# A change to a kernel

A Trainium2 kernel in raw Bass. Each change is traced through the code before it is run; then its result is given, and at the end why.

## The inputs

From the reference program:

~~~python
D_MODEL = 1024
BATCH = 1
SEQ = 1024
DEPTH = 2
GRID_W = 64
CTX_LEN = 256
ROPE_BASE = 10000.0
A_HEADS = 4
A_DQK = D_MODEL // (8 * A_HEADS)
A_DV = 2 * A_DQK
A_WIDTH = A_HEADS * A_DV
A_QK = A_HEADS * 2 * A_DQK
Q_BLOCK = 128
B_HEADS = 4
B_DK = D_MODEL // (4 * B_HEADS)
B_DV = D_MODEL // (4 * B_HEADS)
B_WIDTH = B_HEADS * B_DV
B_QK = B_HEADS * B_DK
RET_CHUNK = 128
RET_LOG_GAMMA = tuple(math.log(1.0 - 2.0 ** (-5 - h)) for h in range(B_HEADS))
C_GROUPS = 4
C_WIDTH = D_MODEL // 4
C_GW = C_WIDTH // C_GROUPS
POOL_WINDOWS = (2, 4, 8, 16)
D_WIDTH = D_MODEL // 4
CONV_K = 31
MIX_WIDTH = A_WIDTH + B_WIDTH + C_WIDTH + D_WIDTH
D_FF = ((8 * D_MODEL + 3 * 256 - 1) // (3 * 256)) * 256
COL_SIZES = (A_QK, A_WIDTH, B_QK, B_WIDTH, A_QK, B_QK, B_WIDTH, B_WIDTH, C_WIDTH, 2 * D_WIDTH)
CTX_COLS = A_QK + A_WIDTH + B_QK + B_WIDTH
IN_COLS = sum(COL_SIZES)
kernel_name = 'hybrid_diffusion_parallel_groups'
_drawn_inputs = setup_inputs
def setup_inputs(seed: int = 0) -> dict:
    key = jax.random.key(seed)
    ks = jax.random.split(key, 28)
    L, D = DEPTH, D_MODEL
    def nrm(k, shape, s):
        return jax.random.normal(k, shape, jnp.float32) * s
    def gain(k, shape):
        return 1.0 + 0.1 * jax.random.normal(k, shape, jnp.float32)
    return {
        'x': nrm(ks[0], (BATCH, SEQ, D), 1.0),
        'c': nrm(ks[1], (BATCH, D), 1.0),
        'ctx': nrm(ks[2], (BATCH, CTX_LEN, D), 1.0),
        'c_ctx': nrm(ks[3], (D,), 1.0),
        'w_ada': nrm(ks[4], (L, D, 6 * D), 0.5 * D ** -0.5),
        'b_ada': nrm(ks[5], (L, 6 * D), 0.02),
        'g_pre_mix': gain(ks[6], (L, D)),
        'g_post_mix': gain(ks[7], (L, D)),
        'g_pre_ffn': gain(ks[8], (L, D)),
        'g_post_ffn': gain(ks[9], (L, D)),
        'w_in': nrm(ks[10], (L, D, IN_COLS), D ** -0.5),
        'w_out': nrm(ks[11], (L, MIX_WIDTH, D), MIX_WIDTH ** -0.5),
        'lam_q1': nrm(ks[12], (L, A_DQK), 0.1),
        'lam_k1': nrm(ks[13], (L, A_DQK), 0.1),
        'lam_q2': nrm(ks[14], (L, A_DQK), 0.1),
        'lam_k2': nrm(ks[15], (L, A_DQK), 0.1),
        'g_subln': gain(ks[16], (L, A_DV)),
        'w_pool': nrm(ks[17], (L, C_GROUPS, C_GW, C_GW), C_GW ** -0.5),
        's_pool': 0.5 + 0.1 * jax.random.normal(ks[18], (L, C_WIDTH), jnp.float32),
        'conv_w': nrm(ks[19], (L, CONV_K, 1, D_WIDTH), CONV_K ** -0.5),
        'conv_b': nrm(ks[20], (L, D_WIDTH), 0.02),
        'conv_ln_g': gain(ks[21], (L, D_WIDTH)),
        'conv_ln_b': nrm(ks[22], (L, D_WIDTH), 0.02),
        'w_conv_out': nrm(ks[23], (L, D_WIDTH, D_WIDTH), D_WIDTH ** -0.5),
        'w_ffn_gate': nrm(ks[24], (L, D, D_FF), D ** -0.5),
        'w_ffn_up': nrm(ks[25], (L, D, D_FF), D ** -0.5),
        'w_ffn_down': nrm(ks[26], (L, D_FF, D), D_FF ** -0.5),
    }
def setup_inputs(seed=0):
    import zlib
    import numpy as np
    out = dict(_drawn_inputs(seed))
    spreads = {}
    factors = {'lam_q1': 26.857,
     'lam_k1': 5.361,
     'lam_q2': 8.0,
     'lam_k2': 200.0,
     'conv_b': 8.0,
     'conv_ln_g': 2.724,
     'conv_ln_b': 35.899,
     'g_subln': 3.816,
     's_pool': 3.522}
    for name, (base, spread) in spreads.items():
        noise = np.random.default_rng([zlib.crc32(name.encode()), seed]).standard_normal(out[name].shape)
        drawn = base * np.exp(spread * noise) if base else spread * noise
        out[name] = jnp.asarray(drawn.astype(out[name].dtype))
    for name, factor in factors.items():
        out[name] = (out[name] * factor).astype(out[name].dtype)
    return out
~~~

## The kernel

This version passes the check below. Parts that the changes do not touch are left out, as marked.

~~~python
import math
from contextlib import ExitStack
import numpy as np
import concourse.bass as bass
from concourse import mybir
ALU = mybir.AluOpType
ACT = mybir.ActivationFunctionType
AX = mybir.AxisListType
F32 = mybir.dt.float32
F16 = mybir.dt.float16
P = 128
D = 1024
KD = D // P
LAYERS = 2
CTX, LAT = 256, 1024
TOK = CTX + LAT
NTILE = TOK // P
# ... lines 18 to 22 left out
HA, DQ, DV = 4, 32, 64
HB, DK = 4, 64
TAPS, HALF = 31, 15
PADW = HALF + CTX + HALF + LAT + HALF
SEG = ((HALF, 0, CTX), (2 * HALF + CTX, CTX, LAT))
WS, XS = 64.0, 16.0
UNS = 1.0 / (WS * XS)
H, U, G, Y = 0, 8, 16, 24
# ... lines 31 to 43 left out
def spans(t0):
    return [(a, min(a + 512, TOK)) for a in range(t0, TOK, 512)]
class Chain:
    def __init__(self, eng, s):
        self.eng, self.s, self.base, self.k = eng, s, 0, 0
    def link(self, ins):
        ins.then_inc(self.s, 1)
        self.k += 1
        self.eng.wait_ge(self.s, self.base + self.k)
    def enter(self, r, per):
        self.outer = self.base + self.k
        self.base, self.k = self.outer + r * per, 0
    def leave(self, n, per):
        assert self.k == per, (self.k, per)
        self.base, self.k = self.outer + n * per, 0
def build(nc, a, out):
    with ExitStack() as ctx:
        def sb(name, shape, dt=F32):
            return ctx.enter_context(nc.sbuf_tensor(name, shape, dt))
        def sem(name):
            return ctx.enter_context(nc.semaphore(name))
        R = sb("R", [P, 32, TOK])
        X = sb("X", [P, 4 * PADW])
        stage = sb("stage", [P, 2, KD, P])
        whi = sb("whi", [P, 2, KD, P], F16)
        wlo = sb("wlo", [P, 2, KD, P], F16)
        ident = sb("ident", [P, P])
        ones = sb("ones", [P, P])
        perm = sb("perm", [P, P])
        blockm = sb("blockm", [P, P])
# ... lines 74 to 92 stand in the diff
        def hl(row, part, c0, c1):
            return R16[:, row, part * TOK + c0:part * TOK + c1]
        def hlr(row, n, part, c0, w):
            return R16[:, row:row + n, bass.ds(part * TOK + c0, w)]
        def slot(s, t0=0):
            return PSF[:, 1536 * s:1536 * s + TOK - t0]
        def sm(l, k, i=0, n=1):
            at = SM_AT[k][0] + i
            return small[:, l, at:at + n]
# ... lines 102 to 108 left out
        Vst = X[:, 0:NTILE * 256].bitcast(F16).rearrange("p (t h x e) -> p t h x e", t=NTILE, h=HA, x=2)
# ... lines 110 to 113 left out
        Kst = R16[:, G:G + 4, :].rearrange("p r t -> p (r t)").rearrange("p (h t) -> p h t", h=8)
        Qst = R16[:, G + 4:G + 8, :].rearrange("p r t -> p (r t)").rearrange("p (h t) -> p h t", h=8)
        RB = R[:, 18:20, :].rearrange("p r t -> p (r t)")
        dmask = RB[:, 0:1024].rearrange("p (d h c) -> p d h c", d=2, h=HB)
        pmask = RB[:, 1024:2048].rearrange("p (d h c) -> p d h c", d=2, h=HB)
        ysum = RB[:, 2048:2560]
# ... lines 120 to 127 stand in the diff
        PER_LAYER = dict(
            cd_tab=64, pads_zero=1, glu=2, conv=TAPS * 4, pooled=2, pool_ps=6, pool_hi=6, pool_done=6,
            mean_ps=1, centered=2, cd_sq=2, var_ps=1, ln_root=1, zed=2, zed_tanh=2, silu=2, pw_ps=6, pw_hi=6, pw_done=6,
# ... lines 131 to 133 left out
            sc_ps=NTILE, masked=NTILE, y_ps=NTILE, y_mid=NTILE, y_sq=NTILE, y_var=NTILE, y_pow=NTILE, y_norm=NTILE,
            yt_ps=NTILE, yb_sum=NTILE, yb_hi=NTILE, yb_done=NTILE,
# ... lines 136 to 149 stand in the diff
        def unit0(l, stage, part=0):
            at = l * LAYER_UNITS
            if stage == "in":
                return at
            at += NIN
            if stage == "out":
                return at
            at += KD
            for q in range(part):
                at += 2 * FPARTS[q] + KD
            return at if stage == "gu" else at + 2 * FPARTS[part]
# ... lines 161 to 173 left out
        def first_tok(l):
            return CTX if l == LAYERS - 1 else 0
        def segs(l):
            return SEG[1:] if first_tok(l) else SEG
        def streams(t0):
            return [(0, CTX, TOK)] if t0 else [(1, 0, CTX), (0, CTX, TOK)]
        def attend_runs(l):
            runs = [("l", CT, NTILE - CT, NTILE)]
# ... lines 182 to 187 stand in the diff
            if n > 2 * start + 2:
                with eng.Fori(start, n // 2 - 1) as r:
                    for j in range(2):
                        body(2 * r + j, j, r)
            for j in range(2):
# ... lines 193 to 215 stand in the diff
                    for j in range(2):
                        sp.dma_start(stage[:, j, 0:K, :], src[j]).then_inc(w_landed[j], 16)
                    start = 1
                if start == n // 2:
                    return
                with sp.Fori(start, n // 2) as r:
                    for j in range(2):
                        sp.wait_ge(S["w_lo"], 2 * r + (u0 + j - 1))
                        sp.dma_start(stage[:, j, 0:K, :], src[bass.ds(2 * r + j, 1)].rearrange("a p k m -> p (a k) m")
# ... lines 225 to 231 stand in the diff
                    sp.dma_start(R[:, Y + j, :], a["cnt"][j]).then_inc(S["cd_tab"], 16)
                sp.dma_start(SW[:, :], a["swb"][l]).then_inc(S["cd_tab"], 16)
                sp.dma_start(perm[:, :], a["permB"]).then_inc(S["cd_tab"], 16)
                ahead = CD_UNITS + B_UNITS + 2
                stream(unit0(l, "in") + 2, ahead - 2, KD, a["w_in"][l][2:ahead])
                sp.wait_ge(S["silu"], at("silu", l) + 2)
                for j in range(2):
                    sp.dma_start(xrow(2 + j), a["ropeB"][j]).then_inc(S["b_tab"], 16)
                sp.wait_ge(S["tr_ps"], at("tr_ps", l) + NTILE)
                sp.dma_start(RB[:, 0:1024], a["dmask"]).then_inc(S["d_tab"], 16)
                sp.wait_ge(S["yb_done"], at("yb_done", l) + NTILE - first_tok(l) // P)
                for j in range(2):
                    sp.dma_start(xrow(2 + j), a["ropeA"][j]).then_inc(S["a_tab"], 16)
# ... lines 245 to 251 stand in the diff
                    stream(unit0(l, "down", q), KD, nf, a[f"w_down{q}"][l])
                    f0 += nf
            for d in range(KD):
                sp.wait_ge(S["h_rows"], 2 * KD * LAYERS - KD + d + 1)
                sp.dma_start(out[d], R[:, H + d, CTX:TOK]).then_inc(S["out_done"], 16)
            sp.wait_ge(S["out_done"], 16 * KD)
        @block.tensor
        def _(pe):
            mm = nc.tensor.matmul
            def gemm_unit(u, j, K, row0, t0):
# ... lines 262 to 270 left out
                last.then_inc(S["units"], 1)
            def gemm(u0, n, K, row0, t0):
                pairs(pe, n, lambda i, j, r: gemm_unit(i + u0, j, K, row0, t0), start=int(u0 == 0))
            def sum_rows(inst, t0):
                pe.wait_ge(S["sq_used"], KD * (inst + 1))
                for c0, c1 in spans(t0):
                    last = mm(slot(0, t0)[:, c0 - t0:c1 - t0], ones[:, :], xrow(0)[:, c0:c1], start=True, stop=True)
                last.then_inc(S["sumsq"], 1)
            def attend(l, run, t_first, nt, nk):
# ... lines 280 to 359 stand in the diff
                u0 = unit0(l, "in")
                pe.wait_ge(S["u_done"], 2 * KD * l + KD)
                pe.wait_ge(S["root"], 4 * l + 1)
                gemm(u0, CD_UNITS, KD, U, t0)
# ... lines 364 to 451 left out
                def retained_out(t):
# ... lines 453 to 461 left out
                    for dr in range(2):
                        for q in range(2):
                            st = T[:, 512 + (t % 2) * 256 + q * P:512 + (t % 2) * 256 + (q + 1) * P] if dr == 0 \
# ... lines 465 to 491 left out
                def rotate_and_stack(i):
# ... lines 493 to 503 left out
                    def stack(c):
# ... lines 505 to 507 left out
                        for j in range(4):
# ... lines 509 to 511 left out
                            for x in range(2):
                                col = 192 + 32 * x if key else 64 * x
# ... lines 514 to 558 left out
        def _(act):
            A = nc.scalar.activation
# ... lines 561 to 566 left out
            def units(u0, n, evac):
# ... lines 568 to 595 left out
            def attend(l, run, t_first, nt, nk):
                s = lambda n: S[f"{n}_{run}{l}"]
                groups = key_groups(nk)
                NG, keys = len(groups), nk * P
                def exps(r, h, c):
                    n = 4 * r + h
                    act.wait_ge(s("nbias"), 2 * n + (c + 1))
                    if not (isinstance(r, int) and n < 2):
# ... lines 604 to 644 stand in the diff
            act.wait_ge(S["lam_dots"], 1)
            A(lamv[:, 4:8], lamv[:, 0:4], ACT.Exp).then_inc(S["lam_exp"], 1)
            act.wait_ge(S["h_in"], 16 * KD)
            for d in range(KD):
                if d >= 2:
                    act.wait_ge(S["sq_used"], d - 1)
                A(xrow(2 + d % 2), R[:, H + d, :], ACT.Square).then_inc(S["sq_ready"], 1)
# ... lines 652 to 662 stand in the diff
                    for p0, c0, n in segs(l):
                        last = A(dst[:, p0:p0 + n], slot(j, t0)[:, c0 - t0:c0 - t0 + n], kind,
# ... lines 665 to 722 left out
                def stack_out(i):
                    ch = spans(tr[i])
                    done = sum(len(spans(tr[x])) for x in range(i))
                    dst = Kst if i < 2 else Qst
# ... lines 727 to 740 left out
                for t in range(NTILE):
                    act.wait_ge(S["vt_ps"], at("vt_ps", l) + t + 1)
                    A(Vst[:, t, :, 0, :], PS[:, 6 + t % 2, 0:256].rearrange("p (h e) -> p h e", h=HA),
                      ACT.Copy).then_inc(S["vt_hi"], 1)
                for run, t_first, nt, nk in attend_runs(l):
                    attend(l, run, t_first, nt, nk)
                def out_evac(i, j, r):
                    act.wait_ge(S["sq_used"], i + (KD * (4 * l + 1) - 1))
                    A(xrow(2 + j)[:, t0:], slot(j, t0), ACT.Square, scale=UNS).then_inc(S["sq_ready"], 1)
                    A(R[:, bass.ds(U + i, 1), t0:], slot(j, t0), ACT.Copy, scale=UNS).then_inc(S["slot_free"], 1)
                units(unit0(l, "out"), KD, out_evac)
# ... lines 752 to 757 stand in the diff
                    def ffn_evac(i, j, r):
                        if j == 0:
                            act.wait_ge(S["slot_free"], i + (unit0(l, "gu", q) - 1))
                            A(xrow(1)[:, t0:], slot(0, t0), ACT.Tanh, scale=UNS * 0.5).then_inc(S["g_tanh"], 1)
                        else:
                            act.wait_ge(S["slot_free"], i + (unit0(l, "gu", q) + 1))
                            A(hlr(G + r, 1, 0, t0, TOK - t0) if isinstance(r, int) else
                              R16[:, bass.ds(G + r, 1), t0:TOK], xrow(3)[:, t0:], ACT.Copy).then_inc(S["ffn_hi"], 1)
# ... lines 766 to 780 left out
        def _(dve):
            TS, TT, STT = nc.vector.tensor_scalar, nc.vector.tensor_tensor, nc.vector.scalar_tensor_tensor
            RED = nc.vector.tensor_reduce
# ... lines 784 to 788 left out
            def units(u0, n, evac, wait=True):
# ... lines 790 to 830 left out
            def attend(l, run, t_first, nt, nk):
                s = lambda n: S[f"{n}_{run}{l}"]
                groups = key_groups(nk)
                NG, keys = len(groups), nk * P
                def maxima(r, h, c):
                    n = 4 * r + h
                    dve.wait_ge(s("scores"), 2 * n + (c + 1))
                    own.link(RED(smax[:, h % 2, c:c + 1], slot(c)[:, 0:keys], AX.X, ALU.max))
                    if not (isinstance(r, int) and n < 2):
# ... lines 840 to 851 stand in the diff
                    d1, d2 = den[:, h % 2, 0:1], den[:, h % 2, 1:2]
# ... lines 853 to 907 stand in the diff
            RED(lamv[:, 0:4], T[:, 256:384].rearrange("p (m e) -> p m e", m=4), AX.X, ALU.add).then_inc(S["lam_dots"], 1)
            dve.wait_ge(S["c_tanh"], 1)
            cs = csil[:, :, :].rearrange("p k s -> p (k s)")
            own.link(STT(cs, T[:, 768:784], 1.0, cs, ALU.add, ALU.mult))
            TS(cs, cs, 0.5, None, ALU.mult).then_inc(S["csil"], 1)
            dve.wait_ge(S["lam_exp"], 1)
            dve.wait_ge(S["lam_dots"], 1)
# ... lines 915 to 917 left out
            own.link(TT(lamv[:, 14:16], s2[:, :, 0], s2[:, :, 1], ALU.max))
            for l in range(LAYERS):
                own.link(TS(lamv[:, 10 + l:11 + l], lamv[:, 8 + l:9 + l], -1.0, -LAM_INIT[l], ALU.mult, ALU.add))
                own.link(TS(sm(l, "g_sub"), sm(l, "g_sub"), XS * (1.0 - LAM_INIT[l]), None, ALU.mult))
# ... lines 922 to 944 stand in the diff
                u0 = unit0(l, "in")
                scale_rows(l, 0, 0)
# ... lines 947 to 958 left out
                def tap(n):
                    for x, (j, (p0, c0, w)) in enumerate(lanes):
                        acc = R[:, Y + 6 + j, c0:c0 + w]
                        wv = small[:, l, bass.ds(SM_AT["conv_w"][0] + j * TAPS + n, 1)]
                        src = Xpad[:, j, bass.ds(p0 - HALF + n, w)]
# ... lines 964 to 1104 left out
                def rotate(i):
# ... lines 1106 to 1108 left out
                    def turn(c):
                        c0, c1 = ch[c]
                        w = c1 - c0
                        dve.wait_ge(S["perm_ps"], at("perm_ps", l) + done + c + 1)
                        TT(T[:, 0:w], PS[:, 6, 0:w], xrow(3)[:, c0:c1], ALU.mult)
                        own.link(TT(row[:, c0:c1], row[:, c0:c1], xrow(2)[:, c0:c1], ALU.mult))
                        if done + c:
                            dve.wait_ge(S["rot_lo"], at("rot_lo", l) + done + c)
                        TT(T[:, 512:512 + w], row[:, c0:c1], T[:, 0:w], ALU.add).then_inc(S["rot"], 1)
                        dve.wait_ge(S["rot_hi"], at("rot_hi", l) + done + c + 1)
                        TT(hl(Y + i % 2, 0, 2 * c0 + w, 2 * c0 + 2 * w), T[:, 512:512 + w],
                           hl(Y + i % 2, 0, 2 * c0, 2 * c0 + w), ALU.subtract).then_inc(S["rot_lo"], 1)
# ... lines 1121 to 1127 left out
                for t in range(NTILE):
                    dve.wait_ge(S["vt_hi"], at("vt_hi", l) + t + 1)
                    TT(Vst[:, t, :, 1, :], PS[:, 6 + t % 2, 0:256].rearrange("p (h e) -> p h e", h=HA),
# ... lines 1131 to 1136 stand in the diff
                inverse_root(4 * l + 2, t0)
                scale_rows(l, 1, t0)
                done = 0
                for q, nf in enumerate(FPARTS):
                    def ffn_evac(i, j, r):
                        if j == 0:
                            dve.wait_ge(S["g_tanh"], at("g_tanh", l) + r + (done + 1))
                            STT(xrow(2)[:, t0:], xrow(1)[:, t0:], 1.0, slot(0, t0), ALU.add, ALU.mult).then_inc(S["slot_free"], 1)
# ... lines 1145 to 1165 left out
        def _(pool):
            TT = nc.gpsimd.tensor_tensor
# ... lines 1168 to 1184 left out
            for l in range(LAYERS):
# ... lines 1186 to 1198 left out
                for j in range(2):
                    pool.wait_ge(S["slot_free"], u0 + 1 + j)
                    src = Gpad[:, 2 + j, :]
# ... lines 1202 to 1226 left out
def _tables():
    f = np.float32
    tok = np.arange(LAT)
    row, col = (tok // 64).astype(f), (tok % 64).astype(f)
# ... lines 1231 to 1253 left out
    rtab = np.zeros((P, 18))
# ... lines 1255 to 1265 left out
        for n, c0 in ((CTX, 0), (LAT, CTX)):
# ... lines 1267 to 1269 left out
    blockm = np.kron(np.eye(2), np.ones((64, 64)))
# ... lines 1271 to 1321 left out
~~~

## The check

Each version is built for the chip and then run in the instruction-level simulator with its race detector on. The run must end, and the outputs must be finite and agree with the reference within bounds. A version can fail by a data race, a semaphore race, a deadlock, NaN or inf, wrong values, a read of memory that it has not written, or a refusal by the build. The simulator fills memory that was never written with NaN and refuses most reads of bytes that still belong to an earlier tile. The race detector takes semaphore waits and drains, with what follows from them, as order. Queue order serves between TensorE's matmuls and transposes, except in the row-tile case below; on another engine it does not order a compute instruction's write after an earlier compute instruction's read, whatever the distance. It also counts as data races, when nothing orders them, two engines on one PSUM bank and 32-partition quadrant, reads included; two matmuls from different row tiles of one tiling mode into one bank and quadrant; and two Pool instructions in which different Q7 cores both read or both write the same 16 partitions, the cores being counted from each operand's start partition. A wait on an engine's compute instruction covers its earlier compute instructions. Most reads of SBUF or PSUM bytes last written under another tensor's name are refused, padding included.

## Change 1, to the kernel above

~~~diff
--- before.py
+++ after.py
@@ -74,19 +74,20 @@
         SW = sb("SW", [P, 768])
         T = sb("T", [P, 1024])
         small = sb("small", [P, LAYERS, SM_W])
-        rtab = sb("rtab", [P, 18])
         vec = sb("vec", [P, LAYERS, 3, 2, 2, KD])
         csil = sb("csil", [P, KD, 2])
-        lamv = sb("lamv", [P, 16])
-        tiny = sb("tiny", [P, 36])
+        bada = sb("bada", [P, 48])
+        tiny = sb("tiny", [P, 44])
+        lamv = tiny[:, 8:24]
+        rtab = tiny[:, 26:44]
         nhalf = tiny[:, 0:1]
         epsv = tiny[:, 1:3]
         smax = tiny[:, 4:8].rearrange("p (b c) -> p b c", b=2)
         nbias = tiny[:, 8:12].rearrange("p (b c) -> p b c", b=2)
         den = tiny[:, 12:16].rearrange("p (b c) -> p b c", b=2)
-        beta = tiny[:, 16:18]
-        rl = tiny[:, 20:24]
+        beta = tiny[:, 24:26]
         st8 = sb("st8", [P, 4, 8])
+        rl, rinv = st8[:, 3, 0:4], st8[:, 3, 4:8]
         PS = ctx.enter_context(nc.psum_tensor("PS", [P, 8, 512], F32))
         R16 = R[:, :, :].rearrange("p r t -> p (r t)").bitcast(F16).rearrange("p (r t) -> p r t", r=32)
         PSF = PS[:, :, :].rearrange("p b t -> p (b t)")
@@ -120,8 +121,8 @@
         P1 = [R[:, U + i, :] for i in range(2)]
         P2 = [R[:, U + 2 + i, :] for i in range(2)]
         Wt = [R[:, U + 4 + i, :] for i in range(2)]
-        WTb = R16[:, U + 6, 0:2048].rearrange("p (b x c) -> p b x c", b=2, x=2)
-        AO = R[:, U + 7, 0:1024].rearrange("p (i h e) -> p i h e", i=4, h=HA)
+        WTb = [R16[:, U + 6, c0:c0 + 2 * w].rearrange("p (x c) -> p x c", x=2) for c0, w in ((0, 512), (1024, 512), (2048, 256))]
+        AO = R[:, U + 7, 0:768].rearrange("p (i h e) -> p i h e", i=3, h=HA)
         cross = rtab[:, 0:8]
         wend = rtab[:, 8:16]
         g128 = rtab[:, 16:18]
@@ -136,14 +137,15 @@
             a_tab=64, perm_ps=12, rot=12, rot_hi=12, rot_lo=12, stk_ps=48, stk_done=48,
             vt_ps=NTILE, vt_hi=NTILE, vt_done=NTILE, g_tanh=NF, ffn_hi=NF, ffn_lo=NF)
         S = {n: sem(n) for n in
-             ("consts smalls csil c_tanh lam_dots lam_exp ada_used vec_ready small_const w_hi w_lo units "
+             ("consts smalls b_ada csil c_tanh lam_dots lam_exp ada_used vec_ready small_const w_hi w_lo units "
               "slot_free act_own dve_own pool_own h_in out_done sq_ready sq_used sumsq root u_scaled u_hi u_done h_rows").split()}
         S |= {n: sem(n) for n in PER_LAYER}
         ada_landed = [sem(f"ada_landed{i}") for i in range(8)]
         w_landed = [sem(f"w_landed{j}") for j in range(2)]
+        ring_landed = [sem(f"ring_landed{j}") for j in range(3)]
         for l in range(LAYERS):
             for run in (("c", "l") if l < LAYERS - 1 else ("l",)):
-                for n in "scores nbias exps w wt_ps wt_hi wt_lo pv o_lo o_sum o_var o_pow o_norm ot_ps ot_hi ot_done".split():
+                for n in "scores nbias exps w wt_ps wt_hi wt_lo pv o_sum o_var o_pow o_norm ot_ps ot_hi ot_done".split():
                     S[f"{n}_{run}{l}"] = sem(f"{n}_{run}_{l}")
         def at(name, l):
             return PER_LAYER[name] * l
@@ -182,6 +184,18 @@
             return runs if first_tok(l) else [("c", 0, CT, CT)] + runs
         def key_groups(nk):
             return [(g, min(4, nk - g)) for g in range(0, nk, 4)]
+        def turned(p, w):
+            return PS[:, 6, 0:w] if p < 2 else PSF[:, 1536 + TOK:1536 + TOK + w]
+        def back(r, h, n):
+            return (r, h - n) if h >= n else (r - 1, HA + h - n)
+        ADA_FIRST = 2 * KD
+        ADA_PER = (6, 4)
+        ADA_SLOTS = (3, 2)
+        ADA_COL = 7 * 512 + HA * DV
+        ADA_STEPS = ({0: (0, 1), 2: (2, 3), 3: (4, 5)}, {0: (0,), 2: (1, 2), 3: (3,)})
+        ring = [X[:, 2560:3584], X[:, 3584:4608], T[:, :]]
+        def ada0(l):
+            return ADA_FIRST + sum(ADA_PER[:l]) * (LAT // P)
         def pairs(eng, n, body, start=0):
             for i in range(2 * start):
                 body(i, i, 0)
@@ -193,23 +207,18 @@
                 body(n - 2 + j, j, n // 2 - 1)
         @block.sync
         def _(sp):
-            for name, dst in (("ident", ident), ("ones", ones), ("blockm", blockm), ("rtab", rtab)):
-                sp.dma_start(dst[:, :], a[name]).then_inc(S["consts"], 16)
             sp.dma_start(small[:, :, :], a["small"]).then_inc(S["smalls"], 16)
             sp.dma_start(csil[:, :, :], a["c2"]).then_inc(S["smalls"], 16)
             sp.dma_start(T[:, 0:256], a["lam"]).then_inc(S["smalls"], 16)
-            sp.dma_start(R[:, Y + 7, 0:LAYERS * 48], a["b_ada"]).then_inc(S["smalls"], 16)
-            def ada_slot(i):
-                return R[:, G + i, 0:1024].rearrange("p (k m) -> p k m", k=KD)
-            for i in range(8):
-                sp.dma_start(ada_slot(i), a["w_ada"][i]).then_inc(ada_landed[i], 16)
+            sp.dma_start(bada[:, 0:ADA_FIRST], a["b_ada"][:, 0:ADA_FIRST]).then_inc(S["b_ada"], 16)
+            sp.dma_start(ones[:, :], a["ones"]).then_inc(S["smalls"], 16)
             for d in range(KD):
                 sp.dma_start(R[:, H + d, :], a["x"][d]).then_inc(S["h_in"], 16)
-            with sp.Fori(1, LAYERS * 6) as r:
-                for i in range(8):
-                    sp.wait_ge(S["ada_used"], 8 * r + (i - 7))
-                    sp.dma_start(ada_slot(i), a["w_ada"][bass.ds(8 * r + i, 1)].rearrange("a p k m -> p (a k) m")
-                                 ).then_inc(ada_landed[i], 16)
+            for i in range(ADA_FIRST):
+                sp.dma_start(R[:, G + i, 0:1024].rearrange("p (k m) -> p k m", k=KD), a["w_ada"][i]
+                             ).then_inc(ada_landed[i % 8], 16)
+            for name, dst in (("ident", ident), ("blockm", blockm), ("rtab", rtab)):
+                sp.dma_start(dst[:, :], a[name]).then_inc(S["consts"], 16)
             def stream(u0, n, K, src):
                 start = 0
                 if u0 == 0:
@@ -225,7 +234,9 @@
                                      ).then_inc(w_landed[j], 16)
             for l in range(LAYERS):
                 stream(unit0(l, "in"), 2, KD, a["w_in"][l][0:2])
-                if l:
+                if l == 0:
+                    sp.wait_ge(S["ada_used"], ADA_FIRST)
+                else:
                     sp.wait_ge(S["h_rows"], 2 * KD * l)
                     sp.wait_ge(S["stk_ps"], at("stk_ps", l-1) + 4 * 2 * (len(spans(0)) + len(spans(first_tok(l - 1)))))
                 for j in range(2):
@@ -245,7 +256,19 @@
                 sp.dma_start(SW[:, 0:704], a["stk"]).then_inc(S["a_tab"], 16)
                 sp.dma_start(perm[:, :], a["permA"]).then_inc(S["a_tab"], 16)
                 stream(unit0(l, "in") + ahead, NIN - ahead, KD, a["w_in"][l][ahead:NIN])
-                stream(unit0(l, "out"), KD, KD, a["w_out"][l])
+                stream(unit0(l, "out"), 2, KD, a["w_out"][l][0:2])
+                sp.wait_ge(S["rot_lo"], at("rot_lo", l) + 2 * (len(spans(0)) + len(spans(first_tok(l)))))
+                sp.wait_ge(S["vec_ready"], l + 1)
+                n_ada = ADA_PER[l] * (LAT // P)
+                sp.dma_start(bada[:, 0:n_ada], a["b_ada"][:, ada0(l):ada0(l) + n_ada]).then_inc(S["b_ada"], 16)
+                with sp.Fori(0, LAT // P) as r:
+                    for i in range(ADA_PER[l]):
+                        j = i % ADA_SLOTS[l]
+                        sp.wait_ge(S["ada_used"], ADA_PER[l] * r + (ada0(l) + i - ADA_SLOTS[l] + 1))
+                        sp.dma_start(ring[j].rearrange("p (k m) -> p k m", k=KD),
+                                     a["w_ada"][bass.ds(ADA_PER[l] * r + (ada0(l) + i), 1)].rearrange("a p k m -> p (a k) m")
+                                     ).then_inc(ring_landed[j], 16)
+                stream(unit0(l, "out") + 2, KD - 2, KD, a["w_out"][l][2:KD])
                 f0 = 0
                 for q, nf in enumerate(FPARTS):
                     stream(unit0(l, "gu", q), 2 * nf, KD, a["w_gu"][l][2 * f0:2 * (f0 + nf)])
@@ -280,80 +303,105 @@
                 s = lambda n: S[f"{n}_{run}{l}"]
                 groups = key_groups(nk)
                 NG, keys = len(groups), nk * P
-                def scores(r, h):
+                def scores(r, h, c):
                     n = 4 * r + h
-                    for c in range(2):
-                        if not (isinstance(r, int) and n == 0):
-                            pe.wait_ge(s("exps"), 2 * n + (c - 1))
-                        for k0 in range(0, keys, 512):
-                            k1 = min(k0 + 512, keys)
-                            last = mm(slot(c)[:, k0:k1], Qst[:, 2 * h + c, bass.ds((t_first + r) * P, P)],
-                                      Kst[:, 2 * h + c, k0:k1], start=True, stop=True)
-                        last.then_inc(s("scores"), 1)
-                def mix(r, h):
+                    if not (isinstance(r, int) and n == 0):
+                        pe.wait_ge(s("exps"), 2 * n + (c - 1))
+                    if c and NG == 3 and not (isinstance(r, int) and n < 2):
+                        pe.wait_ge(s("wt_lo"), NG * n - NG)
+                    for k0 in range(0, keys, 512):
+                        k1 = min(k0 + 512, keys)
+                        last = mm(slot(c)[:, k0:k1], Qst[:, 2 * h + c, bass.ds((t_first + r) * P, P)],
+                                  Kst[:, 2 * h + c, k0:k1], start=True, stop=True)
+                    last.then_inc(s("scores"), 1)
+                def turn(r, h, p):
                     n = 4 * r + h
-                    def turn(g):
-                        k0, m = groups[g]
-                        if g == 0:
-                            pe.wait_ge(s("w"), n + 1)
-                        if not (isinstance(r, int) and NG * n + g == 0):
-                            pe.wait_ge(s("wt_lo"), NG * n + g)
-                        for i in range(m):
-                            last = nc.tensor.transpose(PS[:, 6, i * P:(i + 1) * P],
-                                                       Wt[h % 2][:, (k0 + i) * P:(k0 + i + 1) * P], ident[:, :])
-                        last.then_inc(s("wt_ps"), 1)
-                    def values(g):
-                        k0, m = groups[g]
-                        pe.wait_ge(s("wt_lo"), NG * n + (g + 1))
-                        if g == 0 and h == 0 and not (isinstance(r, int) and r == 0):
-                            pe.wait_ge(s("o_sum"), r)
-                        for i in range(m):
-                            for x in range(2):
-                                last = mm(PS[:, 7, h * P:(h + 1) * P],
-                                          WTb[:, (NG * h + g) % 2, x, i * P:(i + 1) * P],
-                                          Vst[:, k0 + i, h, :, :],
-                                          start=(k0 + i == 0 and x == 0), stop=(k0 + i == nk - 1 and x == 1))
-                        last.then_inc(s("pv"), 1)
-                    if h == 1 and not (isinstance(r, int) and r == 0):
-                        pe.wait_ge(s("ot_done"), r)
-                    for g in range(NG):
-                        turn(g)
-                        if g:
-                            values(g - 1)
-                    values(NG - 1)
+                    k0, m = groups[p]
+                    if p == 0:
+                        pe.wait_ge(s("w"), n + 1)
+                    if p == 2:
+                        pe.wait_ge(s("exps"), 2 * n + 4 if not (isinstance(r, int) and n == 4 * nt - 1) else 2 * n + 2)
+                    elif not (isinstance(r, int) and n == 0 and p == 0):
+                        pe.wait_ge(s("wt_lo"), NG * n + p)
+                    o = turned(p, m * P)
+                    for i in range(m):
+                        last = nc.tensor.transpose(o[:, i * P:(i + 1) * P],
+                                                   Wt[h % 2][:, (k0 + i) * P:(k0 + i + 1) * P], ident[:, :])
+                    last.then_inc(s("wt_ps"), 1)
+                def values(r, h, p):
+                    n = 4 * r + h
+                    k0, m = groups[p]
+                    pe.wait_ge(s("wt_lo"), NG * n + (p + 1))
+                    if p == 0 and h == 0 and not (isinstance(r, int) and r == 0):
+                        pe.wait_ge(s("o_sum"), r)
+                    for i in range(m):
+                        for q, (x, v) in enumerate(((0, 0), (0, 1), (1, 0))):
+                            last = mm(PS[:, 7, h * DV:(h + 1) * DV], WTb[p][:, x, i * P:(i + 1) * P],
+                                      Vst[:, k0 + i, h, v, :],
+                                      start=(k0 + i == 0 and q == 0), stop=(p == NG - 1 and i == m - 1 and q == 2))
+                    last.then_inc(s("pv"), 1)
+                def modulation(r, h):
+                    if run != "l":
+                        return
+                    for i in ADA_STEPS[l].get(h, ()):
+                        j = i % ADA_SLOTS[l]
+                        pe.wait_ge(ring_landed[j], 32 * r + (2 * (LAT // P) * 16 * l + 16 * (i // ADA_SLOTS[l] + 1)))
+                        for k in range(KD):
+                            last = mm(PSF[:, bass.ds(2 * ADA_PER[l] * r + (ADA_COL + 2 * i), 2)],
+                                      ring[j][:, k * P:(k + 1) * P], csil[:, k, :], start=(k == 0), stop=(k == KD - 1))
+                        last.then_inc(S["ada_used"], 1)
                 def turn_out(r):
                     pe.wait_ge(s("o_norm"), r + 1)
-                    if not (isinstance(r, int) and r == nt - 1):
-                        pe.wait_ge(s("wt_lo"), NG * (4 * r + 5))
                     for j in range(2):
                         last = nc.tensor.transpose(PS[:, 6, j * P:(j + 1) * P],
-                                                   AO[:, 3, :, :].rearrange("p h e -> p (h e)")[:, j * P:(j + 1) * P],
+                                                   AO[:, 2, :, :].rearrange("p h e -> p (h e)")[:, j * P:(j + 1) * P],
                                                    ident[:, :])
                     last.then_inc(s("ot_ps"), 1)
-                def tile(r, first=False):
+                def finish(r, h):
+                    for p in range(1, NG):
+                        turn(r, h, p)
+                    for p in range(min(NG, 2)):
+                        values(r, h, p)
+                def tile(r, first=False, last=False):
                     for h in range(HA):
-                        scores(r, h)
-                        if h:
-                            mix(r, h - 1)
-                            if h == 1 and not first:
-                                turn_out(r - 1)
-                        elif not first:
-                            mix(r - 1, HA - 1)
+                        two = h >= 2 or not first
+                        if two:
+                            finish(*back(r, h, 2))
+                        scores(r, h, 1)
+                        if two and NG == 3:
+                            values(*back(r, h, 2), 2)
+                        if h == 2 and not first:
+                            turn_out(r - 1)
+                        if h or not first:
+                            if h == 2 and not first:
+                                pe.wait_ge(s("ot_done"), r)
+                            turn(*back(r, h, 1), 0)
+                        if h < HA - 1 or not last:
+                            scores(*((r, h + 1) if h < HA - 1 else (r + 1, 0)), 0)
+                        modulation(r, h)
+                scores(0, 0, 0)
                 tile(0, first=True)
-                with pe.Fori(1, nt) as r:
-                    tile(r)
-                mix(nt - 1, HA - 1)
+                if nt > 2:
+                    with pe.Fori(1, nt - 1) as r:
+                        tile(r)
+                tile(nt - 1, last=True)
+                for h in (HA - 2, HA - 1):
+                    if h == HA - 1:
+                        turn(nt - 1, h, 0)
+                    finish(nt - 1, h)
+                    if NG == 3:
+                        values(nt - 1, h, 2)
                 turn_out(nt - 1)
+            pe.wait_ge(S["smalls"], 64)
+            sum_rows(0, 0)
             pe.wait_ge(S["csil"], 1)
-            with pe.Fori(0, LAYERS * 6) as r:
-                for i in range(8):
-                    pe.wait_ge(ada_landed[i], 16 * r + 16)
-                    for k in range(KD):
-                        last = mm(PSF[:, bass.ds(16 * r + (3072 + 2 * i), 2)], R[:, G + i, k * P:(k + 1) * P],
-                                  csil[:, k, :], start=(k == 0), stop=(k == KD - 1))
-                    last.then_inc(S["ada_used"], 1)
-            pe.wait_ge(S["consts"], 64)
-            sum_rows(0, 0)
+            for i in range(ADA_FIRST):
+                pe.wait_ge(ada_landed[i % 8], 32)
+                for k in range(KD):
+                    last = mm(PSF[:, 3072 + 2 * i:3074 + 2 * i], R[:, G + i, k * P:(k + 1) * P],
+                              csil[:, k, :], start=(k == 0), stop=(k == KD - 1))
+                last.then_inc(S["ada_used"], 1)
+            pe.wait_ge(S["consts"], 48)
             for l in range(LAYERS):
                 t0 = first_tok(l)
                 sp0 = spans(t0)
@@ -604,41 +652,35 @@
                         act.wait_ge(s("w"), n - 1)
                     A((P1, P2)[c][h % 2][:, 0:keys], slot(c)[:, 0:keys], ACT.Exp, scale=SCORE,
                       bias=nbias[:, h % 2, c:c + 1], accum_out=den[:, h % 2, c:c + 1]).then_inc(s("exps"), 1)
-                def wt_hi(r, h, g):
+                def wt_hi(r, h, p):
                     n = 4 * r + h
-                    w = groups[g][1] * P
-                    act.wait_ge(s("wt_ps"), NG * n + (g + 1))
-                    if not (isinstance(r, int) and NG * n + g < 2):
-                        act.wait_ge(s("pv"), NG * n + (g - 1))
-                    A(WTb[:, (NG * h + g) % 2, 0, 0:w], PS[:, 6, 0:w], ACT.Copy).then_inc(s("wt_hi"), 1)
-                def o_lo(r):
-                    act.wait_ge(s("pv"), NG * (4 * r + 4))
-                    A(AO[:, 0, :, :], PS[:, 7, :].rearrange("p (h e) -> p h e", h=HA)[:, :, DV:2 * DV],
-                      ACT.Copy).then_inc(s("o_lo"), 1)
+                    w = groups[p][1] * P
+                    act.wait_ge(s("wt_ps"), NG * n + (p + 1))
+                    if not (isinstance(r, int) and n == 0):
+                        act.wait_ge(s("pv"), NG * n + (p + 1 - NG))
+                    A(WTb[p][:, 0, 0:w], turned(p, w), ACT.Copy).then_inc(s("wt_hi"), 1)
                 def out_hi(r):
                     act.wait_ge(s("ot_ps"), r + 1)
                     A(hlr(Y, 2, 0, (t_first + r) * P, P), PS[:, 6, 0:256].rearrange("p (j t) -> p j t", j=2),
                       ACT.Copy, scale=sm(l, "g_sub")).then_inc(s("ot_hi"), 1)
                 def tile(r, first=False):
                     for h in range(HA):
-                        rr, hh = (r, h - 1) if h else (r - 1, HA - 1)
+                        if h >= 2 or not first:
+                            for p in range(1, NG):
+                                wt_hi(*back(r, h, 2), p)
                         exps(r, h, 0)
+                        if h == 2 and not first:
+                            out_hi(r - 1)
                         if h or not first:
-                            wt_hi(rr, hh, 0)
+                            wt_hi(*back(r, h, 1), 0)
                         exps(r, h, 1)
-                        if h or not first:
-                            for g in range(1, NG):
-                                wt_hi(rr, hh, g)
-                            if h == 0:
-                                o_lo(r - 1)
-                            if h == 1 and not first:
-                                out_hi(r - 1)
                 tile(0, first=True)
                 with act.Fori(1, nt) as r:
                     tile(r)
-                for g in range(NG):
-                    wt_hi(nt - 1, HA - 1, g)
-                o_lo(nt - 1)
+                for p in range(1, NG):
+                    wt_hi(nt - 1, HA - 2, p)
+                for p in range(NG):
+                    wt_hi(nt - 1, HA - 1, p)
                 out_hi(nt - 1)
             act.wait_ge(S["smalls"], 64)
             A(T[:, 768:784], csil[:, :, :].rearrange("p k s -> p (k s)"), ACT.Tanh, scale=0.5).then_inc(S["c_tanh"], 1)
@@ -652,11 +694,11 @@
             act.wait_ge(S["small_const"], 3)
             root(0, 0)
             hi_part(0, 0, UK[0])
-            act.wait_ge(S["vec_ready"], 1)
             for l in range(LAYERS):
                 t0 = first_tok(l)
                 sp0 = spans(t0)
                 u0 = unit0(l, "in")
+                act.wait_ge(S["vec_ready"], l + 1)
                 modulate(l, 0, t0 * 0)
                 def cd_evac(i, j, r):
                     kind, dst = ((ACT.Copy, Gpad[:, 2 + j, :]), (ACT.Tanh, Gpad[:, j, :]), (ACT.Copy, Xpad[:, j, :]))[r]
@@ -752,6 +794,7 @@
                 root(4 * l + 1, t0)
                 squares_of_h(4 * l + 2, t0, 2 * KD * l)
                 root(4 * l + 2, t0)
+                act.wait_ge(S["vec_ready"], l + 2)
                 modulate(l, 1, t0)
                 done = 0
                 for q, nf in enumerate(FPARTS):
@@ -840,12 +883,11 @@
                         dve.wait_ge(s("exps"), 2 * n + (c - 3))
                     TS(nbias[:, h % 2, c:c + 1], smax[:, h % 2, c:c + 1], -SCORE, lamv[:, 12 + l:13 + l] if c == 0 else None,
                        ALU.mult, ALU.add if c == 0 else ALU.bypass).then_inc(s("nbias"), 1)
-                def wt_lo(r, h, g):
+                def wt_lo(r, h, p):
                     n = 4 * r + h
-                    w = groups[g][1] * P
-                    dve.wait_ge(s("wt_hi"), NG * n + (g + 1))
-                    TT(WTb[:, (NG * h + g) % 2, 1, 0:w], PS[:, 6, 0:w], WTb[:, (NG * h + g) % 2, 0, 0:w],
-                       ALU.subtract).then_inc(s("wt_lo"), 1)
+                    w = groups[p][1] * P
+                    dve.wait_ge(s("wt_hi"), NG * n + (p + 1))
+                    TT(WTb[p][:, 1, 0:w], turned(p, w), WTb[p][:, 0, 0:w], ALU.subtract).then_inc(s("wt_lo"), 1)
                 def combine(r, h):
                     n = 4 * r + h
                     dve.wait_ge(s("exps"), 2 * n + 2)
@@ -853,55 +895,81 @@
                     TS(rl[:, h:h + 1], d1, XS, None, ALU.mult)
                     own.link(nc.vector.reciprocal(beta[:, 1:2], d2))
                     own.link(STT(beta[:, 0:1], d1, lamv[:, 10 + l:11 + l], beta[:, 1:2], ALU.mult, ALU.mult))
+                    if not (isinstance(r, int) and n < 2):
+                        dve.wait_ge(s("wt_ps"), NG * n - NG)
                     STT(Wt[h % 2][:, 0:keys], P2[h % 2][:, 0:keys], beta[:, 0:1], P1[h % 2][:, 0:keys],
                         ALU.mult, ALU.add).then_inc(s("w"), 1)
+                    if h == HA - 1:
+                        own.link(nc.vector.reciprocal(rinv[:, :], rl[:, :]))
                 def out_sum(r):
-                    dve.wait_ge(s("o_lo"), r + 1)
-                    O = PS[:, 7, :].rearrange("p (h e) -> p h e", h=HA)[:, :, 0:DV]
-                    TT(AO[:, 1, :, :], O, AO[:, 0, :, :], ALU.add).then_inc(s("o_sum"), 1)
+                    dve.wait_ge(s("pv"), NG * (4 * r + 4))
+                    TT(AO[:, 0, :, :], PS[:, 7, 0:256].rearrange("p (h e) -> p h e", h=HA),
+                       rinv[:, :].rearrange("p (h e) -> p h e", e=1).to_broadcast([P, HA, DV]), ALU.mult).then_inc(s("o_sum"), 1)
                     dve.wait_ge(s("o_sum"), r + 1)
-                    own.link(nc.vector.reciprocal(rl[:, :], rl[:, :]))
-                    own.link(TT(AO[:, 1, :, :], AO[:, 1, :, :], rl[:, :].rearrange("p (h e) -> p h e", e=1).to_broadcast([P, HA, DV]), ALU.mult))
-                    own.link(TT(AO[:, 2, :, :], AO[:, 1, :, :], AO[:, 1, :, :], ALU.mult))
-                    own.link(RED(st8[:, 0, 0:4], AO[:, 2, :, :], AX.X, ALU.add))
+                    own.link(TT(AO[:, 1, :, :], AO[:, 0, :, :], AO[:, 0, :, :], ALU.mult))
+                    own.link(RED(st8[:, 0, 0:4], AO[:, 1, :, :], AX.X, ALU.add))
                     TS(st8[:, 1, 0:4], st8[:, 0, 0:4], 1.0 / DV, 1e-5, ALU.mult, ALU.add).then_inc(s("o_var"), 1)
                 def out_norm(r):
                     dve.wait_ge(s("o_pow"), r + 1)
-                    TT(AO[:, 3, :, :], AO[:, 1, :, :], st8[:, 2, 0:4].rearrange("p (h e) -> p h e", e=1).to_broadcast([P, HA, DV]),
+                    if not (isinstance(r, int) and r == 0):
+                        dve.wait_ge(s("ot_ps"), r)
+                    TT(AO[:, 2, :, :], AO[:, 0, :, :], st8[:, 2, 0:4].rearrange("p (h e) -> p h e", e=1).to_broadcast([P, HA, DV]),
                        ALU.mult).then_inc(s("o_norm"), 1)
                 def out_lo(r):
                     dve.wait_ge(s("ot_hi"), r + 1)
                     STT(hlr(Y, 2, 1, (t_first + r) * P, P), PS[:, 6, 0:256].rearrange("p (j t) -> p j t", j=2),
                         sm(l, "g_sub"), hlr(Y, 2, 0, (t_first + r) * P, P), ALU.mult, ALU.subtract).then_inc(s("ot_done"), 1)
                 def tile(r, first=False):
-                    per = 22 if first else 26
                     for h in range(HA):
-                        rr, hh = (r, h - 1) if h else (r - 1, HA - 1)
                         maxima(r, h, 0)
-                        if h == 1 and not first:
+                        if h >= 2 or not first:
+                            for p in range(1, NG):
+                                wt_lo(*back(r, h, 2), p)
+                        if h == 2 and not first:
                             out_norm(r - 1)
                         if h or not first:
-                            wt_lo(rr, hh, 0)
+                            combine(*back(r, h, 1))
+                        if h == 2 and not first:
+                            out_lo(r - 1)
                         maxima(r, h, 1)
+                        if h == 1 and not first:
+                            out_sum(r - 1)
                         if h or not first:
-                            for g in range(1, NG):
-                                wt_lo(rr, hh, g)
-                            if h == 0:
-                                out_sum(r - 1)
-                            if h == 1 and not first:
-                                out_lo(r - 1)
-                        combine(r, h)
-                per = 4 * 4 + 4
+                            wt_lo(*back(r, h, 1), 0)
+                per = 8 + 8 + 1 + 2
                 tile(0, first=True)
                 with dve.Fori(1, nt) as r:
                     own.enter(r - 1, per)
                     tile(r)
                 own.leave(nt - 1, per)
-                for g in range(NG):
-                    wt_lo(nt - 1, HA - 1, g)
+                for p in range(1, NG):
+                    wt_lo(nt - 1, HA - 2, p)
+                combine(nt - 1, HA - 1)
+                for p in range(NG):
+                    wt_lo(nt - 1, HA - 1, p)
                 out_sum(nt - 1)
                 out_norm(nt - 1)
                 out_lo(nt - 1)
+            def modulation(group, first, n, col):
+                dve.wait_ge(S["ada_used"], first + n)
+                dve.wait_ge(S["b_ada"], 16 * group + 16)
+                mod = T[:, 384:384 + 2 * n]
+                own.link(TT(mod.rearrange("p (m s) -> p m s", s=2), PSF[:, col:col + 2 * n].rearrange("p (m s) -> p m s", s=2),
+                            bada[:, 0:n].rearrange("p (m s) -> p m s", s=1).to_broadcast([P, n, 2]), ALU.add))
+                for b in range(n // KD):
+                    l, m = divmod(first // KD + b, 6)
+                    norm, kind = divmod(m, 3)
+                    src = mod[:, 2 * KD * b:2 * KD * (b + 1)].rearrange("p (d s) -> p s d", s=2)
+                    gain = sm(l, "g_post" if kind == 2 else "g_pre", KD * norm, KD).rearrange(
+                        "p (s d) -> p s d", s=1).to_broadcast([P, 2, KD])
+                    if kind == 0:
+                        last = TS(vec[:, l, 1, norm], src, XS, None, ALU.mult)
+                    elif kind == 1:
+                        own.link(STT(vec[:, l, 0, norm], src, 1.0, gain, ALU.add, ALU.mult))
+                        last = TS(vec[:, l, 0, norm], vec[:, l, 0, norm], XS, None, ALU.mult)
+                    else:
+                        last = TT(vec[:, l, 2, norm], src, gain, ALU.mult)
+                last.then_inc(S["vec_ready"], 1)
             dve.wait_ge(S["smalls"], 64)
             lamq = T[:, 0:256].rearrange("p (m x e) -> p m x e", m=4, x=2)
             own.link(TT(T[:, 256:384].rearrange("p (m e) -> p m e", m=4), lamq[:, :, 0, :], lamq[:, :, 1, :], ALU.mult))
@@ -922,23 +990,8 @@
                 own.link(TS(sm(l, "s_pool", 0, 2), sm(l, "s_pool", 0, 2), XS, None, ALU.mult))
             own.link(TS(lamv[:, 12:14], lamv[:, 14:16], 0.0, -1.0, ALU.max, ALU.mult))
             lo_part(0, 0, UK[0])
-            dve.wait_ge(S["ada_used"], LAYERS * 48)
-            for l in range(LAYERS):
-                mod = T[:, 384 + 96 * l:480 + 96 * l].rearrange("p (m d s) -> p m d s", m=6, s=2)
-                own.link(TT(T[:, 384 + 96 * l:480 + 96 * l].rearrange("p (m s) -> p m s", s=2),
-                            PSF[:, 3072 + 96 * l:3168 + 96 * l].rearrange("p (m s) -> p m s", s=2),
-                            R[:, Y + 7, 48 * l:48 * l + 48].rearrange("p (m s) -> p m s", s=1).to_broadcast([P, 48, 2]), ALU.add))
-                for n in range(2):
-                    for st in range(2):
-                        own.link(STT(vec[:, l, 0, n, st, :], mod[:, 3 * n + 1, :, st], 1.0,
-                                     sm(l, "g_pre", KD * n, KD), ALU.add, ALU.mult))
-                        own.link(TS(vec[:, l, 0, n, st, :], vec[:, l, 0, n, st, :], XS, None, ALU.mult))
-                        own.link(TS(vec[:, l, 1, n, st, :], mod[:, 3 * n, :, st], XS, None, ALU.mult))
-                        last = TT(vec[:, l, 2, n, st, :], mod[:, 3 * n + 2, :, st], sm(l, "g_post", KD * n, KD), ALU.mult)
-                        if (l, n, st) == (LAYERS - 1, 1, 1):
-                            last.then_inc(S["vec_ready"], 1)
-            dve.wait_ge(S["vec_ready"], 1)
             inverse_root(0, 0)
+            modulation(0, 0, ADA_FIRST, 3072)
             for l in range(LAYERS):
                 t0 = first_tok(l)
                 sp0 = spans(t0)
@@ -1131,6 +1184,8 @@
                        Vst[:, t, :, 0, :], ALU.subtract).then_inc(S["vt_done"], 1)
                 for run, t_first, nt, nk in attend_runs(l):
                     attend(l, run, t_first, nt, nk)
+                modulation(l + 1, ada0(l), ADA_PER[l] * (LAT // P), ADA_COL)
+                dve.wait_ge(S["vec_ready"], l + 2)
                 units(unit0(l, "out"), KD, lambda i, j, r: None)
                 inverse_root(4 * l + 1, t0)
                 add_to_h(l, 0, U, t0)
~~~

### Trace

1. Hunks in order.
 - Allocation: `rtab` and `lamv` become views of `tiny` (44 columns); `bada` is new; `rl`, `rinv` move to `st8[:, 3]`.
 - `WTb` becomes three buffers and `AO` three planes.
 - Semaphores: `b_ada` and three `ring_landed` added, `o_lo` dropped.
 - New helpers: `turned`, `back`, `ADA_*`, `ring`.
 - SP: 16 ada tiles at the start, the others through `ring` during attention; `w_out` stream split.
 - PE: attention skewed by two heads; modulation matmuls in bank 7; `sum_rows` precedes ada.
 - ACT, DVE: same skew, `o_lo` gone, `modulation()` in three groups, `vec_ready` counted per group.

2. `tiny` overlap. `lamv = tiny[:, 8:24]` covers `nbias` (8:12) and `den` (12:16). Does attention destroy live values? Those bytes are `lamv[:, 0:8]`, the dots and exps of the setup. Attention reads `lamv[:, 10 + l]` and `lamv[:, 12 + l]`, columns 18 to 21. `beta` moved to 24:26 and `rtab` sits at 26:44. No live byte is shared.

3. Space. R 163840, X 21200, stage 8192, whi and wlo 8192, four squares 2048, SW 3072, T 4096, vec 768, csil 64, bada 192, tiny 176, st8 128: 211968. Against about 212,800, about 830 bytes remain for `small`, so SM_W may reach about 104. Its visible keys need about 103 columns. The layout is left out, and growth is only 88 bytes. No overflow is shown.

4. Start. `smalls` counts small, csil, lam, ones: 64, as PE, ACT and DVE wait. `consts` is 48, as PE waits. `ada_landed[i % 8]` receives two DMAs and is waited only at 32, so partial counts cannot deceive. The tiles fill rows G to Y+7; the first `cnt` load waits `ada_used` 16. `sum_rows` no longer follows ada; whether a left-out Pool line relied on that for rows G or Y cannot be seen.

5. DVE setup. Group 0 reads bank 6 after `ada_used` 16, and `mod` is T 384:416, clear of lam and tanh. Blocks 0 and 1 are (layer 0, m 0 and 1). Group 1 starts at 16: blocks 2 to 7 give (0, 2..5), (1, 0), (1, 1). Group 2 starts at 64: (1, 2..5). ACT waits `l + 1` before the first modulate and `l + 2` before the second. `b_ada` waits are 16, 32, 48, and SP reloads `bada` only after `vec_ready` `l + 1`. The removed DVE wait on `vec_ready` matters only if `scale_rows` reads `vec`, and its body is left out; `add_to_h` follows a new wait.

6. Ring. Layer 0 has 6 tiles per trip in 3 slots, so each slot gains 32 per trip and 256 in all. The layer 1 wait starts at `2 * 8 * 16`, also 256. Slot reuse: layer 0, r=0, i=3 waits 17, tile 0 consumed; layer 1, i=1 waits 64. Slots are X 2560:4608, beyond `Vst` (0:2560), and T. Their last readers are the rotations, and SP waits `rot_lo` 12 for layer 0 and 12+10 for layer 1; `rot_lo` follows `rot_hi`. Afterward `out_evac` overwrites xrow(2) only behind later PE units.

7. Does the SP loop starve PE? It waits for attention steps only, and out units 0 and 1 are already requested. Unit 2 needs a weight buffer that unit 0 still holds until after attention. No cycle is visible.

8. Bank 7. Modulation uses columns 256 to 351 while `values` uses 0:256. Could `start=(k == 0)` break an open sum? It runs at h 0, 2 or 3, after `values(..., 2)` completed the earlier head, and the next head begins with a start. The Trainium skill's PSUM page says `first_mm` clears bits, not data, so finished data survives.

9. Can PE write bank 7 while `out_sum` reads it? `out_sum(r-1)` waits for the head 3 `pv` issued in tile r, h=1. `ADA_STEPS` has no key 1. The next bank 7 write is `values(r, 0, 0)` at h=2, behind `o_sum` ≥ r; modulation at h=2 follows it. At r=0, h=0, modulation follows `scores(0, 1, 0)`, which waits `exps` 1, and that comes behind the DVE `nbias`, after all `vt_done`. Ordered.

10. Bank 5. `slot(1)` ends at 2816 and `turned(2, 256)` is 2816:3072, the same bank. For head n, `turn` p=2 waits `exps` 2n+4: head n+1 has left slot 1, its maximum included. `scores(n+2, c=1)` waits `wt_lo` 3(n+2)-3 = 3n+3, so both readers are done. For n=31 the wait is 64, the final count; n=30 also waits 64. Covered, the previous p=2 block too, since `values(n-1, 2)` waited its `wt_lo`.

11. Bank 6. p=0 waits `wt_lo` 3n, p=1 waits 3n+1. `turn_out(r-1)` follows `values(r, 0, 2)`, hence `wt_lo` of head 0 whole, and `turn(r, 1, 0)` waits `ot_done` r. In run c NG is 1; `finish(r, 0)` waits `wt_lo` n+1 before `turn_out`. Between runs `w` ≥ 1 follows the earlier `out_lo`.

12. Deadlock trip, iteration n+2. PE: turns 1, 2 of n, values 0, 1, scores c=1, value 2, turn 0 of n+1, scores of n+3. ACT begins with `wt_hi` 1, 2 of n, which wait `pv` of n-1, already issued in iteration n+1. DVE does maximum 0 (scores issued the trip before), then `wt_lo` 1, 2, which releases scores c=1. Combine n+1 waits `exps` 2n+4 and `wt_ps` 3n, both reached. At h=2, `out_norm`, `turn_out`, `out_hi`, `out_lo` fall in agreeing order. Run c has nt=2: PE skips its loop and ACT and DVE make one trip.

13. Same-engine hazards on DVE. `rl[:, h]` is unlinked, but the following `own.link` waits cover it before `rinv`. `rinv` is rewritten only after the `o_sum` wait. `AO[:, 0]` is rewritten after `out_lo` waited `ot_hi`, which lies behind `o_norm`. `AO[:, 2]` waits `ot_ps`. `Wt` waits `wt_ps` 3n-3, head n-2 turned. Links per tile: 8 maxima, 8 combine, 1 `rinv`, 2 in `out_sum`, 19, as `per` says.

14. Values. The three products drop only low times low. `rinv` is 1/(den·XS), as before. `AO` needs 768 floats; `WTb` ends at fp16 column 2560, the row's width. The new DMAs touch SBUF and DRAM only, and PSUM writes are fp32.

15. Weighing. No printed line yields a fault. The riskiest access is the p=2 transpose into bank 5, closed by the `exps` 2n+4 wait and by `pe.wait_ge(s("wt_lo"), NG * n - NG)`. Remaining doubt lies in left-out Pool and `scale_rows` lines and the narrow space margin. The forecast is a pass.

Verdict before the run: it passes the check (chance of passing: 77 in 100).

### Result

The version passed the check.

## Why change 1 passed

A near version failed with a data race:

~~~text
PsumBankConflict: PSUM bank conflict (core 0): PE WRITE(PS) and the earlier Activation READ(PS) both use PSUM bank 7, partitions 0-31, and nothing orders them: the earlier instruction is Activation instruction #247 and engine PE is only synchronized with Activation instructions through #246.
Prior Instruction I-11163 : ACT Activation wait:S[ot_ps_c_0]>=1 out=[dt.float16@R_set+61440:[[81920, 128], [2560, 2], [1, 128]]] in=[dt.float32@PS_set+3840:[[4096, 128], [1, 256]], 0, dt.float32@small_set+102:[[206, 128], [1, 1]], 0] func=ActivationFunctionType.Copy  update:S[ot_hi_c_0]++1
[cut]
~~~

From that version to this one (the hunks that bear on the fault; 6 others are left out):

~~~diff
--- before.py
+++ after.py
@@ -352,30 +353,31 @@
                 def turn_out(r):
                     pe.wait_ge(s("o_norm"), r + 1)
-                    if not (isinstance(r, int) and r == 0):
-                        pe.wait_ge(s("ot_done"), r)
                     for j in range(2):
-                        last = nc.tensor.transpose(PS[:, 7, 256 + j * P:256 + (j + 1) * P],
+                        last = nc.tensor.transpose(PS[:, 6, j * P:(j + 1) * P],
                                                    AO[:, 2, :, :].rearrange("p h e -> p (h e)")[:, j * P:(j + 1) * P],
                                                    ident[:, :])
                     last.then_inc(s("ot_ps"), 1)
+                def finish(r, h):
+                    for p in range(1, NG):
+                        turn(r, h, p)
+                    for p in range(min(NG, 2)):
+                        values(r, h, p)
                 def tile(r, first=False, last=False):
                     for h in range(HA):
+                        two = h >= 2 or not first
+                        if two:
+                            finish(*back(r, h, 2))
                         scores(r, h, 1)
-                        if h >= 2 or not first:
-                            for p in range(2, NG):
-                                values(*back(r, h, 2), p)
+                        if two and NG == 3:
+                            values(*back(r, h, 2), 2)
+                        if h == 2 and not first:
+                            turn_out(r - 1)
                         if h or not first:
-                            for p in range(min(NG, 2)):
-                                turn(*back(r, h, 1), p)
+                            if h == 2 and not first:
+                                pe.wait_ge(s("ot_done"), r)
+                            turn(*back(r, h, 1), 0)
                         if h < HA - 1 or not last:
                             scores(*((r, h + 1) if h < HA - 1 else (r + 1, 0)), 0)
                         modulation(r, h)
-                        if h or not first:
-                            for p in range(2, NG):
-                                turn(*back(r, h, 1), p)
-                            for p in range(min(NG, 2)):
-                                values(*back(r, h, 1), p)
-                        if h == 3 and not first:
-                            turn_out(r - 1)
                 scores(0, 0, 0)
                 tile(0, first=True)
@@ -384,10 +386,10 @@
                         tile(r)
                 tile(nt - 1, last=True)
-                for p in range(2, NG):
-                    values(nt - 1, HA - 2, p)
-                for p in range(NG):
-                    turn(nt - 1, HA - 1, p)
-                for p in range(NG):
-                    values(nt - 1, HA - 1, p)
+                for h in (HA - 2, HA - 1):
+                    if h == HA - 1:
+                        turn(nt - 1, h, 0)
+                    finish(nt - 1, h)
+                    if NG == 3:
+                        values(nt - 1, h, 2)
                 turn_out(nt - 1)
             pe.wait_ge(S["smalls"], 64)
@@ -660,29 +662,23 @@
                 def out_hi(r):
                     act.wait_ge(s("ot_ps"), r + 1)
-                    A(hlr(Y, 2, 0, (t_first + r) * P, P), PS[:, 7, 256:512].rearrange("p (j t) -> p j t", j=2),
+                    A(hlr(Y, 2, 0, (t_first + r) * P, P), PS[:, 6, 0:256].rearrange("p (j t) -> p j t", j=2),
                       ACT.Copy, scale=sm(l, "g_sub")).then_inc(s("ot_hi"), 1)
                 def tile(r, first=False):
                     for h in range(HA):
                         if h >= 2 or not first:
-                            for p in range(2, NG):
+                            for p in range(1, NG):
                                 wt_hi(*back(r, h, 2), p)
                         exps(r, h, 0)
-                        if h == 0 and not (first or (isinstance(r, int) and r == 1)):
-                            out_hi(r - 2)
+                        if h == 2 and not first:
+                            out_hi(r - 1)
                         if h or not first:
-                            for p in range(min(NG, 2)):
-                                wt_hi(*back(r, h, 1), p)
+                            wt_hi(*back(r, h, 1), 0)
                         exps(r, h, 1)
                 tile(0, first=True)
-                tile(1)
-                if nt > 2:
-                    with act.Fori(2, nt) as r:
-                        tile(r)
-                for p in range(2, NG):
+                with act.Fori(1, nt) as r:
+                    tile(r)
+                for p in range(1, NG):
                     wt_hi(nt - 1, HA - 2, p)
-                for p in range(min(NG, 2)):
-                    wt_hi(nt - 1, HA - 1, p)
-                out_hi(nt - 2)
-                for p in range(2, NG):
+                for p in range(NG):
                     wt_hi(nt - 1, HA - 1, p)
                 out_hi(nt - 1)
@@ -922,5 +918,5 @@
                 def out_lo(r):
                     dve.wait_ge(s("ot_hi"), r + 1)
-                    STT(hlr(Y, 2, 1, (t_first + r) * P, P), PS[:, 7, 256:512].rearrange("p (j t) -> p j t", j=2),
+                    STT(hlr(Y, 2, 1, (t_first + r) * P, P), PS[:, 6, 0:256].rearrange("p (j t) -> p j t", j=2),
                         sm(l, "g_sub"), hlr(Y, 2, 0, (t_first + r) * P, P), ALU.mult, ALU.subtract).then_inc(s("ot_done"), 1)
                 def tile(r, first=False):
@@ -928,33 +924,27 @@
                         maxima(r, h, 0)
                         if h >= 2 or not first:
-                            for p in range(2, NG):
+                            for p in range(1, NG):
                                 wt_lo(*back(r, h, 2), p)
+                        if h == 2 and not first:
+                            out_norm(r - 1)
                         if h or not first:
                             combine(*back(r, h, 1))
-                        if h == 0 and not (first or (isinstance(r, int) and r == 1)):
-                            out_lo(r - 2)
+                        if h == 2 and not first:
+                            out_lo(r - 1)
                         maxima(r, h, 1)
                         if h == 1 and not first:
                             out_sum(r - 1)
-                        if h == 2 and not first:
-                            out_norm(r - 1)
                         if h or not first:
-                            for p in range(min(NG, 2)):
-                                wt_lo(*back(r, h, 1), p)
+                            wt_lo(*back(r, h, 1), 0)
                 per = 8 + 8 + 1 + 2
                 tile(0, first=True)
-                tile(1)
-                if nt > 2:
-                    with dve.Fori(2, nt) as r:
-                        own.enter(r - 2, per)
-                        tile(r)
-                    own.leave(nt - 2, per)
-                for p in range(2, NG):
+                with dve.Fori(1, nt) as r:
+                    own.enter(r - 1, per)
+                    tile(r)
+                own.leave(nt - 1, per)
+                for p in range(1, NG):
                     wt_lo(nt - 1, HA - 2, p)
                 combine(nt - 1, HA - 1)
-                for p in range(min(NG, 2)):
-                    wt_lo(nt - 1, HA - 1, p)
-                out_lo(nt - 2)
-                for p in range(2, NG):
+                for p in range(NG):
                     wt_lo(nt - 1, HA - 1, p)
                 out_sum(nt - 1)
~~~

Banks 6 and 7 could most easily have broken: one receives the turned output, the other the value sums. In this version `turn_out` writes `PS[:, 6, j * P:(j + 1) * P]`, and the next bank 6 transposes in the loop come behind `pe.wait_ge(s("ot_done"), r)`. `ot_done` follows `out_lo`, which waits for `out_hi`. Bank 7 keeps only value sums and modulation; `out_sum` reads the sums, and `pe.wait_ge(s("o_sum"), r)` guards the next tile's first write.

The near version put the turned output into bank 7, columns 256:512. Its message names `out_hi` waiting `ot_ps_c_0` >= 1, offset 3840 = 7·512+256. In that epilogue ACT issues `wt_hi(nt - 1, HA - 1, p)` and then `out_hi(nt - 2)`, with nt 2. PE's `values(nt - 1, HA - 1, p)` waits only `wt_lo`, which covers that `wt_hi` (likely #246) but not the next instruction, #247. The other later bank 7 write of that run, `turn_out(1)`, waited `ot_done`. So the unnamed write is likely that `values`, in disjoint columns.

The deciding rule, from the check, the message and the Trainium skill's PSUM page, counts by bank and quadrant, not by address.

On a chip. No chip run of this version is shown, and a pass in the simulator leaves that open.

The trace in hindsight. The forecast was right. Steps 9 and 11 decided it: `o_sum` guards bank 7 and `ot_done` guards bank 6. Within `attend`, the near version waited `ot_done` only in `turn_out`, so its last `values` was not ordered behind `out_hi` in bank 7. The counts recompute: 211968 bytes without `small`, 19 links per tile, `exps` 64 for the last two heads, `wt_lo` 3n+3. The message's `small` row of 206 floats fits SM_W 103, so 824 bytes go into the about 830 left. The pass settles, for the simulator, the Pool lines of step 4 and the `scale_rows` body of step 5. Step 6's claim about `xrow(2)` rested on a left-out definition.

To carry over. When matmul or transpose outputs move between PSUM banks, list every later PE write into that bank, epilogues included, and check that each waits for the last reader there even if the columns are disjoint.
